# A change to a kernel

A Trainium2 kernel in raw Bass. Each change is traced through the code before it is run; then its result is given, and at the end why.

## The inputs

From the reference program:

~~~python
D_MODEL = 2048
BATCH = 1
SEQ = 512
DEPTH = 1
CHUNK = 64
N_PREV_CHUNKS = 8
BAND = N_PREV_CHUNKS + 1
REL_CLIP = 128
A_HEADS = 8
A_HEAD_DIM = 128
A_WIDTH = A_HEADS * A_HEAD_DIM
LRU_WIDTH = 512
LRU_BLOCKS = 8
LRU_BLOCK_DIM = LRU_WIDTH // LRU_BLOCKS
CONV_WIDTH = 4
LRU_C = 8.0
N_MEM = 256
C_HEADS = 4
C_HEAD_DIM = 128
C_WIDTH = C_HEADS * C_HEAD_DIM
MIX_WIDTH = A_WIDTH + LRU_WIDTH + C_WIDTH
IN_WIDTH = 3 * A_WIDTH + 2 * LRU_WIDTH + C_WIDTH
N_BRANCHES = 3
PEER_HEADS = 8
N_KEYS = 128
N_EXPERTS = N_KEYS * N_KEYS
PEER_QDIM = 256
PEER_HALF = PEER_QDIM // 2
PEER_TOPK = 16
TOK_BLOCK = 128
EPS = 1e-6
NEG = -1e30
kernel_name = "hybrid_chunk_attn_rglru_memxattn_peer"
~~~

The reference program's inputs, by name, type and shape:

~~~text
x: float32 [1, 512, 2048]
mem: float32 [1, 256, 2048]
norm1_g: float32 [2048]
w_in: float32 [2048, 4608]
attn_q_norm_g: float32 [128]
attn_k_norm_g: float32 [128]
rel_bias: float32 [8, 257]
conv_w: float32 [4, 512]
conv_b: float32 [512]
lru_wa: float32 [8, 64, 64]
lru_ba: float32 [512]
lru_wx: float32 [8, 64, 64]
lru_bx: float32 [512]
lru_lambda: float32 [512]
mem_norm_g: float32 [2048]
w_mem_kv: float32 [2048, 1024]
xq_norm_g: float32 [128]
xk_norm_g: float32 [128]
w_gate: float32 [2048, 6144]
b_gate: float32 [6144]
w_branch: float32 [2048, 2048]
w_o: float32 [2048, 2048]
norm2_g: float32 [2048]
w_peer_q: float32 [2048, 2048]
peer_keys: float32 [8, 2, 128, 128]
peer_u: float32 [16384, 2048]
peer_v: float32 [16384, 2048]
~~~

## The kernel

This version passes the check below. Parts that the changes do not touch are left out, as marked.

~~~python
from contextlib import ExitStack
import concourse.bass as bass
import numpy as np
from concourse import mybir
F32 = mybir.dt.float32
U32 = mybir.dt.uint32
F32R = mybir.dt.float32r
ALU = mybir.AluOpType
ACT = mybir.ActivationFunctionType
AX_X = mybir.AxisListType.X
P = 128
D = 2048
KC = D // P
S = 512
# ... lines 15 to 18 left out
HA = 8
HC = 4
DH = 128
LC = 4
# ... lines 23 to 26 left out
PH = 8
NKEYS = 128
TOPK = 16
JG = 8
NG = NKEYS // JG
ND = S - P
TG = TT - 1
TB = 32
# ... lines 35 to 41 stand in the diff
SCALE = float(DH) ** -0.5
SLOTS = 4
T_MK = 0
T_MV = T_MK + HC
T_LRU = T_MV + 4
T_QK = T_LRU + 2 * LC
N_QK = 2 * HA + HC
T_V = T_QK + N_QK
T_MIX = T_V + 8
T_WO = T_MIX + 4 * KC
T_PQ = T_WO + KC
# ... lines 53 to 59 stand in the diff
        self.eng, self.sem, self.start, self.n, self.turn, self.per = eng, sem, 0, 0, None, 0
    def loop(self, turn, per, first=0):
        self.start, self.n, self.turn, self.per = self.start + self.n - first * per, 0, turn, per
    def end(self, turns):
        assert self.n == self.per, (self.n, self.per)
        self.start, self.n, self.turn = self.start + turns * self.per, 0, None
    def did(self, ins):
        ins.then_inc(self.sem, 1)
        self.n += 1
        return self.n
    def wait(self, n=None):
        n = self.start + (self.n if n is None else n)
        self.eng.wait_ge(self.sem, n if self.turn is None else self.turn * self.per + n)
def hybrid_block(nc, x_t, mem_t, g1, g2, gmem, head_g, w_memk, w_memv, w_qk, w_lru_in, w_v, rel_rev,
                 lru_w, lru_vec, w_mix, b_gate, w_o, w_pq, keys, w_exp, u_rows, v_rows, out_t):
    ctx = ExitStack()
    with ctx:
        def sb(name, shape, dt=F32):
            return ctx.enter_context(nc.sbuf_tensor(name, shape, dt))
        def sem(name):
            return ctx.enter_context(nc.semaphore(name))
# ... lines 81 to 85 left out
        bgate = sb("bgate", [P, 3 * KC])
# ... lines 87 to 94 left out
        QM, KV, QC, GL, XL = 0, 4096, 12288, 14336, 16384
        MK, MV, TZ, Z = 18448, 19472, 20496, 22544
        base = -(-nc.sbuf_base // 64) * 64
        def place(name, kib, dims, dt=F32):
            return nc.alloc_sbuf_tensor_at(name, [P, *dims], dt, offset=base + int(kib * 1024))
        xT = place("xT", 0, [KC, S])
        hT = place("hT", 32, [KC, S])
        ring = [place(f"ring{i}", 64 + 8 * i, [16, P]) for i in range(SLOTS)]
        arena = place("arena", 96, [Z + 4096])
        p_hi = place("p_hi", 80, [16, P], F32R)
# ... lines 105 to 110 stand in the diff
        h_lo = place("h_lo", 112, [KC, S], F32R)
        h_tok = place("h_tok", 32, [KC, S])[:, :, ND:]
        g_acc = place("g_acc", 112, [KC, S])[:, :, ND:]
        wt = [place(f"wt{i}", 80 + 16 * i, [NKEYS, TB]) for i in range(2)]
        ohA = [place(f"ohA{i}", 165 + 4 * i, [HT, P]) for i in range(2)]
        ohB = [place(f"ohB{i}", 173 + 4 * i, [HT, P]) for i in range(2)]
        gel_first = place("gel_first", 144, [JG, ND])
        act_hi = place("act_hi", 144, [JG, ND], F32R)
        act_lo = place("act_lo", 156, [JG, ND], F32R)
        wg = place("wg", 168, [NTB, JG, TB])
        gel = [place(f"gel{i}", 180 + 1.5 * i, [ND]) for i in range(2)]
        grow = [place(f"grow{i}", 183 + 8 * i, [D]) for i in range(2)]
        g_idx = place("g_idx", 200.5, [PAIRS], U32)
# ... lines 124 to 126 left out
        g_col = [place(f"g_col{i}", 202.5 + i / 16, [1], U32) for i in range(2)]
        ident_r = place("ident_r", 203, [P], F32R)
        def at(offset, *dims):
            n = int(np.prod(dims))
            v = arena[:, offset:offset + n]
            if len(dims) == 1:
                return v
            names = "abcd"[:len(dims)]
            return v.rearrange(f"p ({' '.join(names)}) -> p {' '.join(names)}", **dict(zip(names[1:], dims[1:])))
# ... lines 136 to 138 left out
        qT = at(QM, HA, S)
        kT = at(KV, HA, S)
        vA = at(KV + 4096, TT, HA * DH)
        qkc = at(QC, HC, S)
        gl = at(GL, LC, S)
# ... lines 144 to 151 left out
        ig = at(XL, LC, S)
        la = at(TZ + 1024, S)
        lr = at(TZ + 1536, S)
        tb = at(TZ, HA, 2 * P)
        s_at = [P * q * (q + 1) // 2 for q in range(TT + 1)]
        s_sb = [at(Z + s_at[TT] * e, s_at[TT]) for e in range(2)]
        pT = [at(Z + 2 * s_at[TT] + (0, 512, 896, 1152)[kt], (TT - kt) * P) for kt in range(TT)]
        pTc = [at(Z + 2 * s_at[TT] + 512 * kt, S) for kt in range(MT)]
        qs = [at(XL + 512 * e, S) for e in range(2)]
# ... lines 161 to 167 stand in the diff
        h2 = [at(Z + 1536 + 512 * i, S) for i in range(2)]
        kys = at(QC, 2 * PH, NKEYS)
        qp = at(GL, SLOTS, S)
        sc = at(XL, SLOTS, TT, NKEYS)
# ... lines 172 to 186 left out
        bank = [ctx.enter_context(nc.psum_tensor(f"bank{i}", [P, S], F32)) for i in range(8)]
# ... lines 188 to 191 left out
        tile_done = sem("tile_done")
# ... lines 193 to 195 left out
        norm_ss = sem("norm_ss")
        norm_rt = sem("norm_rt")
        mem_h, h_ready = sem("mem_h"), sem("h_ready")
        h_made, h_high = sem("h_made"), sem("h_high")
# ... lines 200 to 205 stand in the diff
        lin_copied, v_copied = sem("lin_copied"), sem("v_copied")
        xl_zero = sem("xl_zero")
        lw_zero, lw_in = sem("lw_zero"), sem("lw_in")
        lam_abs, lam_exp, sp_ok = sem("lam_abs"), sem("lam_exp"), sem("sp_ok")
# ... lines 210 to 226 left out
        at_a, at_c = Attention("band"), Attention("cross")
        gate_ok, y_used, merged_ok = sem("gate_ok"), sem("y_used"), sem("merged_ok")
# ... lines 229 to 232 left out
        split_hi, split_lo = sem("split_hi"), sem("split_lo")
        keys_in, pq_copied, pq_scores, sc_copied, sc_free = (
            sem("keys_in"), sem("pq_copied"), sem("pq_scores"), sem("sc_copied"), sem("sc_free"))
        g_shift, g_exp, route_ok, route_tr, route_copied = (
            sem("g_shift"), sem("g_exp"), sem("route_ok"), sem("route_tr"), sem("route_copied"))
        ident_ok, tok_mm, tok_copied = sem("ident_ok"), sem("tok_mm"), sem("tok_copied")
        acc_zero, gath_col, gath_free, gath_gelu, gath_act = (
# ... lines 240 to 245 stand in the diff
        wg_in, u_gelu, act_part, act_ok, y_added = (
            sem("wg_in"), sem("u_gelu"), sem("act_part"), sem("act_ok"), sem("y_added"))
        out_done = sem("out_done")
        wait_held, pool_held = sem("wait_held"), sem("pool_held")
# ... lines 250 to 269 left out
        def _(sync):
            def load(tile, src, turn=None, per=0):
                if tile >= SLOTS or turn is not None:
                    n = tile - SLOTS + 1
                    sync.wait_ge(tile_done, n if turn is None else turn * per + n)
                slot = ring[tile % SLOTS][:, :, :].rearrange("p a b -> p (a b)")
                sync.dma_start(slot, src).then_inc(slot_in[tile % SLOTS], 16)
            def row(w, n):
                return w[bass.ds(n, 1)].rearrange("a p n -> p (a n)")
# ... lines 279 to 286 left out
            def load_half(slot, src):
                sync.dma_start(ring[slot][:, :, :].rearrange("p a b -> p (a b)"), src).then_inc(pair_in[slot], 16)
            for k in range(2):
                sync.wait_ge(tile_done, T_MV + k + 1)
                load_half(k, w_lru_in[k])
            def load_pairs(w, split, first, turns):
                with sync.Fori(0, turns) as t:
                    for k in range(2):
                        sync.wait_ge(quarter_lo, 8 * t + 4 * (split + k + 1))
                        load_half(k, row(w, 2 * t + first + k))
# ... lines 297 to 317 stand in the diff
                sync.dma_start(ring[m_slot][:, :, :].rearrange("p a b -> p (a b)"), src).then_inc(raw_in[m_slot], 16)
            for m_slot in range(2):
                sync.wait_ge(quarter_lo, 4 * (S_WO + KC - 1 + m_slot))
                sync.dma_start(ring[m_slot][:, :, :].rearrange("p a b -> p (a b)"), w_pq[m_slot]).then_inc(raw_in[m_slot], 16)
            with sync.Fori(1, PH) as t:
                for m_slot in range(2):
                    load_raw(2 * t + m_slot, row(w_pq, 2 * t + m_slot))
            for q in range(JG + 2):
                m_slot = q % 2
                load_raw(2 * PH + q, w_exp[q])
            with sync.Fori(0, NTB // 2) as t:
                for b in range(2):
# ... lines 330 to 345 stand in the diff
                for q in range(16):
                    m_slot = q % 2
                    load_raw(16 * g + 2 * PH + q, row(w_exp, 16 * g + q))
            for b in range(4):
# ... lines 350 to 353 left out
        def _(pool):
# ... lines 355 to 362 left out
            def low_part(slot, number):
                for q in range(4):
                    part = slice(4 * q, 4 * q + 4)
                    pool.wait_ge(quarter_hi, 4 * number + q + 1)
                    nc.gpsimd.tensor_tensor(p_lo[:, part, :], ring[slot][:, part, :], p_hi[:, part, :].bitcast(F32),
                                            ALU.subtract).then_inc(quarter_lo, 1)
# ... lines 369 to 372 left out
            pool.wait_ge(lru_ok, LC)
            pool.wait_ge(head_ok, HC + N_QK)
            pool.wait_ge(v_copied, MT + 2 * TT)
            def stage(a, heads, q_of, v_of, v_tiles):
                def q_stage(h, e):
                    nc.gpsimd.tensor_copy(qs[e], q_of[:, bass.ds(h, 1), :].rearrange("p a s -> p (a s)")).then_inc(a.staged_q, 1)
                def v_stage(h, e):
                    nc.gpsimd.tensor_copy(vs[e][:, 0:v_tiles, :], v_of[:, :, bass.ds(h * DH, DH)]).then_inc(a.staged_v, 1)
# ... lines 381 to 383 left out
                with pool.Fori(0, heads // 2 - 1) as t:
                    for e in range(2):
                        pool.wait_ge(a.scores, TT * (2 * t + e + 1))
                        q_stage(2 * t + e + 2, e)
                        pool.wait_ge(a.mixed, 2 * t + e + 1)
                        v_stage(2 * t + e + 2, e)
# ... lines 390 to 398 stand in the diff
                pool.wait_ge(x2_ok, c + 1)
                pool.wait_ge(x2_sum, c + 1)
                xk = xT[:, bass.ds(c, 1), :].rearrange("p a s -> p (a s)")
                nc.gpsimd.tensor_tensor(sqx, xk, xk, ALU.mult).then_inc(x2_sq, 1)
                pool.wait_ge(x2_sq, c + 1)
                nc.gpsimd.tensor_tensor(sumsq, sumsq, sqx, ALU.add).then_inc(x2_sum, 1)
            with pool.Fori(0, KC // 2 - 1) as t:
                for k in range(2):
                    low_part(1 - k, 2 * t + S_WO + 1 + k)
                    add_square(2 * t + k)
            low_part(1, S_WO + KC - 1)
            for c in (KC - 2, KC - 1):
                add_square(c)
            with pool.Fori(0, PH + JG // 2) as t:
                for b in range(2):
# ... lines 414 to 428 stand in the diff
                return nc.scalar.activation(out, in_, func, **kw)
            for dst, src in ((vecs[:, 0:KC], g1), (vecs[:, KC:2 * KC], g2), (vecs[:, 2 * KC:], gmem),
                             (hgain[:, :], head_g), (bgate[:, :], b_gate), (lvec[:, :, :], lru_vec)):
# ... lines 432 to 442 left out
            f(rt[0][:, 0:MEM], bank[6][:, 0:MEM], ACT.Sqrt, scale=1.0 / D, bias=eps[:, 0:1]).then_inc(norm_rt, 1)
# ... lines 444 to 446 left out
            def head_root(n, width, number):
                act_e.wait_ge(head_ss, number)
                f(rt[n % 2][:, 0:width], bank[4 + n % 2][:, 0:width], ACT.Sqrt, scale=1.0 / DH,
                  bias=eps[:, 0:1]).then_inc(head_rt, 1)
            for k in range(HC):
                act_e.wait_ge(tile_done, T_MK + k + 1)
# ... lines 453 to 462 left out
            act_e.wait_ge(head_ok, HC)
            f(rt[0], bank[6][:, :], ACT.Sqrt, scale=1.0 / D, bias=eps[:, 0:1]).then_inc(norm_rt, 1)
            for c in range(KC):
                act_e.wait_ge(h_made, c + 1)
                f(norm_hi[:, c, :], hT[:, c, :]).then_inc(h_high, 1)
            act_e.wait_ge(tile_done, T_MV + 4)
            for m in range(MT):
                f(mv[:, m, :], bank[2 + m][:, :]).then_inc(v_copied, 1)
            def high_part(slot, number, tiles, used, quarters=range(4)):
                act_e.wait_ge(pair_in[slot], 16 * tiles)
                for q in quarters:
                    if q < 3:
                        act_e.wait_ge(part_used, 3 * number + q - 2)
                    else:
                        act_e.wait_ge(tile_done, used)
                    part = slice(4 * q, 4 * q + 4)
                    f(p_hi[:, part, :], ring[slot][:, part, :]).then_inc(quarter_hi, 1)
# ... lines 480 to 516 left out
            def heads(t, first):
                for k in range(4):
                    act_e.wait_ge(tile_done, 4 * t + T_QK + k + 1)
                    f(head_place(t, k), bank[k][:, :]).then_inc(acc_copied, 1)
                    act_e.wait_ge(head_ss, 4 * t + k + HC - 1)
# ... lines 522 to 524 left out
                    act_e.wait_ge(head_ok, 4 * t + k + HC - 1)
# ... lines 526 to 533 left out
            act_e.wait_ge(lru_ok, LC)
            act_e.wait_ge(rel_out, 16)
            act_e.dma_start(tb, bass.AP(rel_dram, P - 1, [[HA * EXT - 1, P], [EXT, HA], [1, 2 * P]])).then_inc(bias_in, 16)
            for half in range(2):
                for n in range(3):
                    two_ahead(T_V + 4 * half + n)
                act_e.wait_ge(tile_done, T_V + 4 * half + 4)
# ... lines 541 to 544 left out
            def attention(a, heads, tiles, s_of, exp_in, turned_ps, dst, scale):
                def exps(h, e):
                    for q in range(TT):
                        act_e.wait_ge(a.shifted, TT * h + q + 1)
                        f(s_of(e, q), exp_in(e, q), ACT.Exp, bias=nmax[:, e, q:q + 1], scale=scale,
                          accum_out=ssum[:, e, q:q + 1]).then_inc(a.exped, 1)
                def copies(h, e, more):
                    act_e.wait_ge(a.mixed, h)
                    for kt in range(tiles):
                        act_e.wait_ge(a.turned, tiles * h + (tiles if kt else 1))
                        f(dst[kt], turned_ps[kt]).then_inc(a.probsT, 1)
                    if more:
                        exps(h + 2, e)
                in_pairs(act_e, heads, exps, copies)
# ... lines 559 to 579 stand in the diff
            f(rt2, bank[6][:, :], ACT.Sqrt, scale=1.0 / D, bias=eps[:, 0:1]).then_inc(norm_rt, 1)
            for c in range(KC):
                act_e.wait_ge(h2_made, c + 1)
                f(h_hi[:, c, :], h2[c % 2]).then_inc(h2_hi, 1)
            def high(n, b, free):
                act_e.wait_ge(raw_in[b], 16 * (n // 2) + 16)
                if free:
                    act_e.wait_ge(tile_done, n + T_PQ - 1)
                f(w_hi[b][:, :, :], ring[b][:, :, :]).then_inc(split_hi, 1)
# ... lines 589 to 591 left out
            def queries(t):
                for k in range(4):
                    act_e.wait_ge(tile_done, 4 * t + T_PQ + k + 1)
# ... lines 595 to 600 left out
            def high_in_turn(t, k):
                b = k % 2
                act_e.wait_ge(raw_in[b], 32 * t + 16 * (k // 2 + 1) + 16)
                act_e.wait_ge(tile_done, 4 * t + T_PQ + k + 1)
                f(w_hi[b][:, :, :], ring[b][:, :, :]).then_inc(split_hi, 1)
# ... lines 606 to 610 left out
            for q in range(JG):
                act_e.wait_ge(tile_done, T_EXP + q + 1)
                f(gel_first[:, q, :], bank[q % 4][:, 0:ND], ACT.Gelu_apprx_tanh).then_inc(u_gelu, 1)
                if q < JG - 2:
                    high(2 * PH + q + 2, q % 2, True)
            act_e.wait_ge(g_shift, 1)
            gv = route[:, 2, :, :, :].rearrange("p m h k -> p (m h k)")
            f(gv, gv, ACT.Exp).then_inc(g_exp, 1)
            for k in range(3):
                act_e.wait_ge(route_tr, k + 1)
                f(routeT[:, k, :], bank[4 + k][:, 0:ND]).then_inc(route_copied, 1)
# ... lines 622 to 635 stand in the diff
                    if q < JG:
                        act_e.wait_ge(act_ok, JG * g + max(q - 1, 0))
                        f(gel[q % 2][:, :], bank[q % 4][:, 0:ND], ACT.Gelu_apprx_tanh).then_inc(u_gelu, 1)
                    if not (last and q >= 14):
                        act_e.wait_ge(raw_in[q % 2], 128 * g + 16 * (PH + q // 2 + 1) + 16)
                        f(w_hi[q % 2][:, :, :], ring[q % 2][:, :, :]).then_inc(split_hi, 1)
            experts(0, False, range(JG, 16))
            with act_e.Fori(1, NG // 2) as g:
                experts(g, False)
            act_e.wait_ge(gath_free, 2 + PAIRS)
# ... lines 646 to 650 left out
        def _(dve):
            v = nc.vector
            st = Steps(dve, dve_step)
# ... lines 654 to 658 left out
            st.wait()
            for c in range(KC):
                v.scalar_tensor_tensor(out=memT[:, c, :], in0=memT[:, c, :], scalar=vecs[:, 2 * KC + c:2 * KC + c + 1],
                                       in1=rt[0][:, 0:MEM], op0=ALU.mult, op1=ALU.mult).then_inc(mem_h, 1)
            dve.wait_ge(rel_in, 16)
            v.tensor_copy(rext[:, 0:P - 1], rext[:, P - 1:P].to_broadcast([HA, P - 1])).then_inc(rel_filled, 1)
            lam = lvec[:, 7, :]
            v.scalar_tensor_tensor(out=sp[:, 0, :], in0=lam, scalar=-1.0, in1=lam, op0=ALU.mult, op1=ALU.max).then_inc(lam_abs, 1)
            def head_norm(n, dst, width, gain, number):
                dve.wait_ge(head_rt, number)
                r = rt[n % 2][:, 0:width]
                st.did(v.reciprocal(r, r))
                st.wait()
# ... lines 672 to 677 left out
            st.wait()
# ... lines 679 to 703 left out
            for k in range(LC):
# ... lines 705 to 707 left out
                for tap in range(1, TAPS):
                    ins = v.scalar_tensor_tensor(out=xc[:, k, :], in0=xl[:, k, tap:tap + S], scalar=lvec[:, tap, k:k + 1],
# ... lines 710 to 747 left out
            def attention(a, heads, scores, s_of, dst, steps):
                def step(h, e, more):
                    for q in range(TT):
                        dve.wait_ge(a.exped, TT * h + q + 1)
                        st.did(v.reciprocal(rinv[:, e, q:q + 1], ssum[:, e, q:q + 1]))
                        st.wait()
                        v.tensor_scalar(s_of(e, q), s_of(e, q), rinv[:, e, q:q + 1], None, ALU.mult).then_inc(a.probs, 1)
# ... lines 755 to 757 left out
                    v.tensor_scalar(dst[:, bass.ds(h, 1), :].rearrange("p a s -> p (a s)"), bank[7][:, :], 1.0, None,
                                    ALU.mult).then_inc(a.out, 1)
# ... lines 760 to 768 left out
            def band_scores(h, e):
                if not isinstance(h, int):
                    dve.wait_ge(at_a.turned, TT * (h - 1))
                for q in range(TT):
# ... lines 773 to 775 left out
                    row = band_s(e, q)
# ... lines 777 to 779 left out
                    v.scalar_tensor_tensor(
                        out=row[:, near:w], in0=bank[q][:, near:w], scalar=SCALE,
                        in1=tb[:, bass.ds(h, 1), 2 * P - (w - near):].rearrange("p a b -> p (a b)"),
                        op0=ALU.mult, op1=ALU.add).then_inc(at_a.taken, 1)
                    if near:
                        st.wait()
                    dve.wait_ge(at_a.taken, TT * h + q + 1)
                    st.did(v.reduce_max(smax[:, e, q:q + 1], row, AX_X))
                    st.wait()
                    v.tensor_scalar(nmax[:, e, q:q + 1], smax[:, e, q:q + 1], -1.0, None, ALU.mult).then_inc(at_a.shifted, 1)
            def cross_scores(h, e):
                for q in range(TT):
                    dve.wait_ge(at_c.scores, TT * h + q + 1)
                    st.did(v.reduce_max(smax[:, e, q:q + 1], bank[q][:, 0:MEM], AX_X))
                    st.wait()
# ... lines 795 to 816 stand in the diff
                    dve.wait_ge(tile_done, 4 * t + T_WO + k + 1)
                    xk = xT[:, bass.ds(4 * t + k, 1), :].rearrange("p a s -> p (a s)")
                    v.tensor_tensor(xk, xk, bank[k][:, :], ALU.add).then_inc(x2_ok, 1)
            dve.wait_ge(norm_rt, 3)
            step(v.reciprocal(rt2, rt2))
            for c in range(KC + 1):
                if c < KC:
                    if c >= 2:
                        dve.wait_ge(h2_ready, c - 1)
                    v.scalar_tensor_tensor(out=h2[c % 2], in0=xT[:, c, :], scalar=vecs[:, KC + c:KC + c + 1],
                                           in1=rt2, op0=ALU.mult, op1=ALU.mult).then_inc(h2_made, 1)
# ... lines 828 to 833 left out
            dve.sem_inc(sc_free, 4)
            def best16(groups):
                def pause():
                    st.wait()
                    dve.sem_inc(wait_held, 1)
                dve.sem_inc(wait_held, 1)
# ... lines 840 to 850 left out
            with dve.Fori(0, PH // 2) as t:
                st.loop(t, 2 * (15 * TT + 12))
                for e in range(2):
                    for side in range(2):
# ... lines 855 to 857 left out
                        dve.sem_inc(sc_free, 1)
# ... lines 859 to 871 left out
                    st.wait()
                    for side, dst in ((0, ires), (1, jres)):
                        st.did(v.reduce_sum(dst.rearrange("p m k -> p (m k)"), pick[:, side, :, :], AX_X))
                    st.wait()
# ... lines 876 to 878 left out
                    st.wait()
# ... lines 880 to 882 left out
            v.tensor_tensor(gv, gv, gmx.unsqueeze(2).to_broadcast([P, TT * PH, TOPK]), ALU.subtract).then_inc(g_shift, 1)
# ... lines 884 to 886 left out
            v.tensor_tensor(gv, gv, grec.unsqueeze(2).to_broadcast([P, TT * PH, TOPK]), ALU.mult).then_inc(route_ok, 1)
# ... lines 888 to 891 left out
            dve.sem_inc(gath_free, 2)
# ... lines 893 to 895 left out
            def one_hots(t, first):
                for q in range(4):
# ... lines 898 to 902 left out
                    for n in range(HT):
                        tok = TB * t + HT * q + n
                        ins = v.tensor_scalar(ohB[q % 2][:, n, :], iota[:, :], routeT[:, 1, bass.ds(tok, 1)],
                                              routeT[:, 2, bass.ds(tok, 1)], ALU.is_equal, ALU.mult)
                    ins.then_inc(oh_b, 1)
            one_hots(0, True)
            with dve.Fori(1, NTB) as t:
                one_hots(t, False)
            def low(b, number):
# ... lines 912 to 919 stand in the diff
                row = grow[q % 2][:, :].rearrange("p (a n) -> p a n", a=KC)
                v.scalar_tensor_tensor(out=row, in0=row, scalar=1.0, in1=h_tok, op0=ALU.mult, op1=ALU.mult,
                                       accum_out=g_dot[:, bass.ds(16 * g + q, 1)]).then_inc(gath_free, 1)
            def gather_add(g, q):
                dve.wait_ge(gath_in[q % 2], 128 * g + 16 * (q // 2) + 16)
                dve.wait_ge(gath_free, 16 * g + q + 2)
# ... lines 926 to 967 stand in the diff
            v.tensor_tensor(g_act[:, :], g_act[:, :], g_w[:, :], ALU.mult).then_inc(gath_act, 1)
            dve.wait_ge(gath_act, 1)
            dve.wait_ge(acc_zero, 1)
            with dve.Fori(NG // 2, NG - 1) as g:
                experts(g, False, gather_add)
            experts(NG - 1, True, gather_add)
            for b in range(4):
                dve.wait_ge(tail_tr, b + 1)
                v.tensor_tensor(xT[:, 4 * b:4 * b + 4, ND:], xT[:, 4 * b:4 * b + 4, ND:],
                                bank[b][:, :].rearrange("p (a n) -> p a n", a=4), ALU.add).then_inc(tail_added, 1)
        @block.tensor
        def _(pe):
            def mm(out, lhsT, rhs, start=True, stop=True):
                return nc.tensor.matmul(out, lhsT, rhs, start=start, stop=stop)
            def project(n, out, rhs, turn=None, per=0, ks=range(KC), inc=True):
# ... lines 983 to 985 left out
                if inc:
                    ins.then_inc(tile_done, 1)
            def head_sum(n, width, number):
                pe.wait_ge(head_sq, number)
                mm(bank[4 + n % 2][:, 0:width], ones[:, :], sq[n % 2][:, 0:width]).then_inc(head_ss, 1)
# ... lines 991 to 1006 left out
            pe.wait_ge(head_rt, HC - 2)
            head_sum(HC - 1, MEM, HC)
            pe.wait_ge(acc_copied, HC)
            pe.wait_ge(head_sq, HC)
# ... lines 1011 to 1018 left out
            def split_mm(out, wh, wl, rh, rl, start, stop):
                mm(out, wh, rh, start=start, stop=False)
                mm(out, wh, rl, start=False, stop=False)
                return mm(out, wl, rh, start=False, stop=stop)
            def project_split(number, out, r_hi, r_lo, between=None):
                for q in range(4):
                    pe.wait_ge(quarter_lo, 4 * number + q + 1)
                    for c in range(4 * q, 4 * q + 4):
                        ins = split_mm(out, p_hi[:, c, :], p_lo[:, c, :], r_hi[:, c, :], r_lo[:, c, :], c == 0, c == KC - 1)
                    ins.then_inc(part_used if q < 3 else tile_done, 1)
                    if q == 0 and between is not None:
                        between()
# ... lines 1031 to 1076 left out
            def band_scores(h, e):
                pe.wait_ge(at_a.staged_q, h + 1)
                pe.wait_ge(at_a.taken, TT * h)
                for q in range(TT):
                    mm(bank[q][:, 0:(q + 1) * P], qs[e][:, q * P:(q + 1) * P],
                       kT[:, bass.ds(h, 1), 0:(q + 1) * P].rearrange("p a s -> p (a s)")).then_inc(at_a.scores, 1)
            def cross_scores(h, e):
                pe.wait_ge(at_c.staged_q, h + 1)
                pe.wait_ge(at_c.exped, TT * h)
                for q in range(TT):
                    mm(bank[q][:, 0:MEM], qs[e][:, q * P:(q + 1) * P],
                       mk[:, bass.ds(h, 1), :].rearrange("p a s -> p (a s)")).then_inc(at_c.scores, 1)
            def attention(a, heads, scores, turn, tiles, mix):
                def step(h, e, more):
                    pe.wait_ge(a.probsT, tiles * h)
# ... lines 1092 to 1098 left out
                    for kt in range(tiles):
                        pe.wait_ge(a.probsT, tiles * h + kt + 1)
# ... lines 1101 to 1109 left out
            def cross_turn(e, q):
                for kt in range(MT):
                    ins = nc.tensor.transpose(bank[4 + kt][:, q * P:(q + 1) * P], cross_s(e, q)[:, kt * P:(kt + 1) * P],
                                              ident[:, :])
                    if q == TT - 1:
                        ins.then_inc(at_c.turned, 1)
            attention(at_a, HA, band_scores, band_turn, TT,
                      lambda e, kt: mm(bank[7][:, kt * P:], vs[e][:, kt, :], pT[kt], start=(kt == 0), stop=(kt == TT - 1)))
            pe.wait_ge(at_a.out, HA)
# ... lines 1119 to 1137 stand in the diff
                    pe.wait_ge(x2_ok, 4 * t)
                    project_split(4 * t + S_WO + k, bank[k][:, :], h_hi, h_lo)
            pe.wait_ge(x2_sum, KC + 1)
            mm(bank[6][:, :], ones[:, :], sumsq).then_inc(norm_ss, 1)
            pe.wait_ge(keys_in, 16)
            def scores(n, k):
                pe.wait_ge(pq_copied, n + 1)
                for m in range(TT):
                    ins = mm(bank[4 + k][:, m * P:(m + 1) * P], qp[:, k, m * P:(m + 1) * P],
                             kys[:, bass.ds(n, 1), :].rearrange("p a n -> p (a n)"))
                ins.then_inc(pq_scores, 1)
            def queries(t, first):
                for k in range(4):
# ... lines 1151 to 1160 left out
                    ins.then_inc(tile_done, 1)
# ... lines 1162 to 1166 left out
            pe.wait_ge(pq_copied, 2 * PH)
# ... lines 1168 to 1172 left out
            def u_products(g):
                for j in range(JG):
                    b = j % 2
                    pe.wait_ge(split_lo, 16 * g + 2 * PH + j + 1)
                    pe.wait_ge(u_gelu, JG * g + max(j - 3, 0))
# ... lines 1178 to 1180 left out
                    ins.then_inc(tile_done, 1)
# ... lines 1182 to 1184 left out
            pe.wait_ge(sc_copied, 2 * PH)
# ... lines 1186 to 1191 left out
            pe.wait_ge(u_gelu, JG)
            def tables(t, first):
                for q in range(4):
                    pe.wait_ge(oh_a, 4 * t + q + 1)
                    pe.wait_ge(oh_b, 4 * t + q + 1)
                    for b in (2 * q, 2 * q + 1):
                        if not first:
                            pe.wait_ge(tab_copied, 8 * t + b - 7)
                        for n in range(4):
                            row = 4 * (b % 2) + n
                            ins = mm(bank[b][:, n * P:(n + 1) * P], ohA[q % 2][:, row, :], ohB[q % 2][:, row, :])
                        ins.then_inc(tab_mm, 1)
            tables(0, True)
# ... lines 1205 to 1211 stand in the diff
                        pe.wait_ge(split_lo, 16 * g + 2 * PH + JG + c // 2 + 1)
                    pe.wait_ge(y_added, KC * g + max(c - 3, 0))
                    for j in range(JG):
                        if c == 0:
# ... lines 1216 to 1228 stand in the diff
                if c % 4 == 3:
                    ins.then_inc(tail_tr, 1)
def stationary(w):
    k, n = w.shape
# ... lines 1233 to 1276 left out
~~~

## The check

Each version is built for the chip and then run in the instruction-level simulator with its race detector on. The run must end, and the outputs must be finite and agree with the reference within bounds. A version can fail by a data race, a semaphore race, a deadlock, NaN or inf, wrong values, a read of memory that it has not written, or a refusal by the build. The simulator fills memory that was never written with NaN and refuses most reads of bytes that still belong to an earlier tile. The race detector takes semaphore waits and drains, with what follows from them, as order. Queue order serves between TensorE's matmuls and transposes, except in the row-tile case below; on another engine it does not order a compute instruction's write after an earlier compute instruction's read, whatever the distance. It also counts as data races, when nothing orders them, two engines on one PSUM bank and 32-partition quadrant, reads included; two matmuls from different row tiles of one tiling mode into one bank and quadrant; and two Pool instructions in which different Q7 cores both read or both write the same 16 partitions, the cores being counted from each operand's start partition. A wait on an engine's compute instruction covers its earlier compute instructions. Most reads of SBUF or PSUM bytes last written under another tensor's name are refused, padding included.

## Change 1, to the kernel above

~~~diff
--- before.py
+++ after.py
@@ -35,7 +35,6 @@
 NTB = ND // TB
 HT = TB // 4
 PAIRS = PH * TOPK
-EARLY = 4
 EPS = 1e-6
 NEG = -1e30
 LOWEST = -3.0e38
@@ -53,7 +52,7 @@
 S_QK = T_QK - T_LRU
 S_V = T_V - T_LRU
 S_MIX = T_MIX - T_LRU
-S_WO = S_MIX + 3 * KC
+S_WO = T_WO - T_LRU
 T_EXP = T_PQ + 2 * PH
 class Steps:
     def __init__(self, eng, sem):
@@ -105,6 +104,9 @@
         p_lo = place("p_lo", 88, [16, P], F32R)
         norm_hi = place("norm_hi", 0, [KC, S], F32R)
         norm_lo = place("norm_lo", 32, [KC, S], F32R)
+        mix_hi = [place("mix_hi_a", 160, [12, S], F32R), place("mix_hi_b", 190.25, [4, S], F32R)]
+        mix_lo = [place("mix_lo_a", 96, [HA, S], F32R), place("mix_lo_b", 152, [LC, S], F32R),
+                  place("mix_lo_c", 144, [HC, S], F32R)]
         w_hi = [place(f"w_hi{i}", 80 + 16 * i, [16, P], F32R) for i in range(2)]
         w_lo = [place(f"w_lo{i}", 88 + 16 * i, [16, P], F32R) for i in range(2)]
         h_hi = place("h_hi", 32, [KC, S], F32R)
@@ -161,7 +163,9 @@
         vs = [at(XL + 1024 + 512 * e, TT, DH) for e in range(2)]
         merged = at(KV, KC, S)
         sig = at(Z, 3, S)
-        prod = at(Z + 1536, 3, S)
+        branches = [qT[:, k, :] for k in range(HA)] + [gl[:, k, :] for k in range(LC)] + [qkc[:, k, :] for k in range(HC)]
+        branch_hi = [mix_hi[k // 12][:, k % 12, :] for k in range(KC)]
+        branch_lo = [mix_lo[w][:, k, :] for w, n in enumerate((HA, LC, HC)) for k in range(n)]
         sumsq = at(Z, S)
         sqx = at(Z + 512, S)
         rt2 = at(Z + 1024, S)
@@ -200,6 +204,7 @@
         pair_in = [sem(f"pair_in{i}") for i in range(2)]
         quarter_hi, quarter_lo = sem("quarter_hi"), sem("quarter_lo")
         part_used = sem("part_used")
+        branch_high, branch_ready = sem("branch_high"), sem("branch_ready")
         x_back, m_hi_ok, m_ready = sem("x_back"), sem("m_hi_ok"), sem("m_ready")
         acc_copied = sem("acc_copied")
         head_sq, head_ss, head_rt, head_ok = sem("head_sq"), sem("head_ss"), sem("head_rt"), sem("head_ok")
@@ -240,6 +245,7 @@
             sem("acc_zero"), sem("gath_col"), sem("gath_free"), sem("gath_gelu"), sem("gath_act"))
         gath_in = [sem(f"gath_in{i}") for i in range(2)]
         tail_tr, tail_added = sem("tail_tr"), sem("tail_added")
+        first_weighed, first_hi = sem("first_weighed"), sem("first_hi")
         oh_a, oh_b = sem("oh_a"), sem("oh_b")
         tab_mm, tab_copied = sem("tab_mm"), sem("tab_copied")
         tab_out = [sem(f"tab_out{i}") for i in range(2)]
@@ -297,21 +303,13 @@
             load_pairs(w_lru_in, 0, 2, LC - 1)
             load_pairs(w_qk, S_QK - 2, 0, N_QK // 2)
             load_pairs(w_v, S_V - 2, 0, 4)
-            with sync.Fori(0, KC) as c:
-                sync.wait_ge(quarter_lo, 12 * c + 4 * S_MIX)
-                load_half(0, row(w_mix, 4 * c))
-                sync.wait_ge(tile_done, 4 * c + T_MIX)
-                load_half(1, row(w_mix, 4 * c + 1))
-                for k in range(2):
-                    sync.wait_ge(quarter_lo, 12 * c + 4 * (S_MIX + k + 1))
-                    load_half(k, row(w_mix, 4 * c + 2 + k))
-            sync.wait_ge(quarter_lo, 4 * S_WO)
-            load_half(0, w_o[0])
+            load_pairs(w_mix, S_MIX - 2, 0, 2 * KC)
+            for k in range(2):
+                sync.wait_ge(quarter_lo, 4 * (S_WO - 1 + k))
+                load_half(k, w_o[k])
             sync.wait_ge(tile_done, T_WO - 1)
             for q in range(4):
                 sync.dma_start(xT[:, 4 * q:4 * q + 4, :], x_t[:, 4 * q:4 * q + 4, :]).then_inc(x_back, 16)
-            sync.wait_ge(tile_done, T_WO)
-            load_half(1, w_o[1])
             load_pairs(w_o, S_WO, 2, KC // 2 - 1)
             def load_raw(m, src):
                 sync.wait_ge(split_lo, m - 1)
@@ -330,16 +328,15 @@
                     sync.wait_ge(tab_copied, 16 * t + 8 * b + 8)
                     sync.dma_start(table_dram[bass.ds(2 * t + b, 1)].rearrange("a p n -> p (a n)"),
                                    wt[b][:, :, :].rearrange("p a b -> p (a b)")).then_inc(tab_out[b], 16)
-            for b in range(2):
-                sync.wait_ge(tab_out[b], 16 * (NTB // 2))
             def load_tables(g):
                 sync.dma_start(wg[:, :, :, :].rearrange("p a b c -> p a (b c)"),
                                table_dram[:, :, bass.ds(JG * TB * g, JG * TB)].rearrange("t p n -> p t n")
                                ).then_inc(wg_in, 16)
-            load_tables(0)
             for q in range(JG + 2, 16):
                 m_slot = q % 2
                 load_raw(2 * PH + q, w_exp[q])
+            for b in range(2):
+                sync.wait_ge(tab_out[b], 16 * (NTB // 2))
             with sync.Fori(1, NG) as g:
                 sync.wait_ge(act_ok, JG * g)
                 load_tables(g)
@@ -390,9 +387,9 @@
             stage(at_a, HA, qT, vA, TT)
             pool.wait_ge(at_a.mixed, HA)
             stage(at_c, HC, qkc, mv, MT)
-            with pool.Fori(0, KC) as c:
-                for slot, k in ((1, 1), (0, 2), (0, 3)):
-                    low_part(slot, 3 * c + S_MIX + k)
+            with pool.Fori(0, 2 * KC) as t:
+                for k in range(2):
+                    low_part(1 - k, 2 * t + S_MIX + 1 + k)
             pool.wait_ge(merged_ok, KC)
             nc.gpsimd.memset(sumsq, 0.0).then_inc(x2_sum, 1)
             def add_square(c):
@@ -414,15 +411,25 @@
                     pool.wait_ge(split_hi, 2 * t + b + 1)
                     nc.gpsimd.tensor_tensor(w_lo[b][:, :, :], ring[b][:, :, :], w_hi[b][:, :, :].bitcast(F32),
                                             ALU.subtract).then_inc(split_lo, 1)
-            for number, rows in enumerate((u_rows, v_rows)):
-                with pool.Fori(0, PAIRS // 2) as t:
-                    for b in range(2):
-                        pool.wait_ge(gath_free, 2 * t + b + 1 + number * PAIRS)
-                        nc.gpsimd.tensor_copy(g_col[b][:, :], g_idx[:, bass.ds(2 * t + b, 1)]).then_inc(gath_col, 1)
-                        pool.wait_ge(gath_col, 2 * t + b + 1 + number * PAIRS)
-                        pool.sem_inc(pool_held, 1)
-                        pool.indirect_dma_start(grow[b][:, :], None, rows, bass.IndirectOffsetOnAxis(g_col[b][:, :], 0)
-                                                ).then_inc(gath_in[b], 16)
+            def gather(number, rows, t):
+                for b in range(2):
+                    pool.wait_ge(gath_free, 2 * t + b + 1 + number * PAIRS)
+                    nc.gpsimd.tensor_copy(g_col[b][:, :], g_idx[:, bass.ds(2 * t + b, 1)]).then_inc(gath_col, 1)
+                    pool.wait_ge(gath_col, 2 * t + b + 1 + number * PAIRS)
+                    pool.sem_inc(pool_held, 1)
+                    pool.indirect_dma_start(grow[b][:, :], None, rows, bass.IndirectOffsetOnAxis(g_col[b][:, :], 0)
+                                            ).then_inc(gath_in[b], 16)
+            gather(0, u_rows, 0)
+            pool.wait_ge(u_gelu, JG)
+            with pool.Fori(0, NTB // 2) as t:
+                for b in range(2):
+                    pool.wait_ge(tab_copied, 16 * t + 8 * b + 8)
+                    part = gel_first[:, :, bass.ds(TB * (2 * t + b), TB)]
+                    nc.gpsimd.tensor_tensor(part, part, wt[b][:, 0:JG, :], ALU.mult).then_inc(first_weighed, 1)
+            with pool.Fori(1, PAIRS // 2) as t:
+                gather(0, u_rows, t)
+            with pool.Fori(0, PAIRS // 2) as t:
+                gather(1, v_rows, t)
         @block.scalar
         def _(act_e):
             def f(out, in_, func=ACT.Copy, **kw):
@@ -559,21 +566,21 @@
             attention(at_a, HA, TT, band_s, band_s, t_ps, pT, 1.0)
             attention(at_c, HC, MT, cross_s, lambda e, q: bank[q][:, 0:MEM], [bank[4][:, :], bank[5][:, :]], pTc, SCALE)
             with act_e.Fori(0, KC) as c:
-                for b in range(3):
-                    slot, tiles = ((1, 1), (0, 2), (0, 3))[b]
-                    high_part(slot, 3 * c + S_MIX + b + 1, 2 * c + S_MIX // 2 + tiles, 4 * c + T_MIX + b + 1)
-                    act_e.wait_ge(tile_done, 4 * c + T_MIX + b + 1)
-                    if b == 0:
-                        act_e.wait_ge(merged_ok, c)
-                    f(sig[:, b, :], bank[b][:, :], ACT.Sigmoid, bias=bgate[:, bass.ds(KC * b + c, 1)]
-                      ).then_inc(gate_ok, 1)
+                for b in range(4):
+                    high_part((b + 1) % 2, 4 * c + S_MIX + b + 1, 2 * c + (S_MIX + b + 1) // 2 + 1, 4 * c + T_MIX + b + 1)
+                    if b < 3:
+                        act_e.wait_ge(tile_done, 4 * c + T_MIX + b + 1)
+                        if b == 0:
+                            act_e.wait_ge(merged_ok, c)
+                        f(sig[:, b, :], bank[b][:, :], ACT.Sigmoid, bias=bgate[:, bass.ds(KC * b + c, 1)]
+                          ).then_inc(gate_ok, 1)
             for c in range(KC):
                 act_e.wait_ge(merged_ok, c + 1)
                 f(h_hi[:, c, :], merged[:, c, :]).then_inc(m_hi_ok, 1)
             with act_e.Fori(0, KC // 2 - 1) as t:
                 for k in range(2):
-                    high_part(1 - k, 2 * t + S_WO + 1 + k, t + (S_MIX + 4 * KC) // 2 + 1 + k, 2 * t + T_WO + k + 1)
-            high_part(1, S_WO + KC - 1, (S_MIX + 4 * KC + KC) // 2, T_WO + KC - 1)
+                    high_part(1 - k, 2 * t + S_WO + 1 + k, t + (S_WO + 1 + k) // 2 + 1, 2 * t + T_WO + k + 1)
+            high_part(1, S_WO + KC - 1, (S_WO + KC) // 2, T_WO + KC - 1)
             act_e.wait_ge(tile_done, T_WO)
             act_e.dma_start(kys, keys).then_inc(keys_in, 16)
             act_e.wait_ge(norm_ss, 3)
@@ -622,14 +629,18 @@
             with act_e.Fori(0, NTB // 2) as t:
                 for b in range(2):
                     act_e.wait_ge(tab_out[b], 16 * t)
+                    act_e.wait_ge(first_weighed, 2 * t)
                     for q in range(8):
                         act_e.wait_ge(tab_mm, 16 * t + 8 * b + q + 1)
                         f(wt[b][:, :, 4 * q:4 * q + 4].rearrange("p j t -> p t j"),
                           bank[q][:, :].rearrange("p (t j) -> p t j", t=4)).then_inc(tab_copied, 1)
-            for b in range(2):
-                act_e.wait_ge(tab_out[b], 16 * (NTB // 2))
-            for m in range(2 * PH + JG, 2 * PH + JG + 2):
-                high(m, m % 2, True)
+            act_e.wait_ge(tab_out[0], 16 * (NTB // 2))
+            high(2 * PH + JG, 0, True)
+            act_e.wait_ge(first_weighed, NTB)
+            for j in range(JG):
+                f(act_lo[:, j, :], gel_first[:, j, :]).then_inc(first_hi, 1)
+            act_e.wait_ge(tab_out[1], 16 * (NTB // 2))
+            high(2 * PH + JG + 1, 1, True)
             def experts(g, last, steps=range(16)):
                 for q in steps:
                     act_e.wait_ge(tile_done, 16 * g + T_EXP + q + 1)
@@ -795,22 +806,34 @@
                     v.tensor_scalar(nmax[:, e, q:q + 1], smax[:, e, q:q + 1], -SCALE, None, ALU.mult).then_inc(at_c.shifted, 1)
             attention(at_a, HA, band_scores, band_s, qT, TT + 2)
             attention(at_c, HC, cross_scores, cross_s, qkc, TT)
-            with dve.Fori(0, KC) as c:
-                st.loop(c, 1)
+            dve.wait_ge(at_c.out, HC)
+            for k in range(KC):
+                v.tensor_copy(branch_hi[k], branches[k]).then_inc(branch_high, 1)
+            for k in range(KC):
+                dve.wait_ge(branch_high, k + 1)
+                v.tensor_tensor(branch_lo[k], branches[k], branch_hi[k].bitcast(F32), ALU.subtract).then_inc(branch_ready, 1)
+            def merge(c):
                 dve.wait_ge(tile_done, 4 * c + T_MIX + 4)
                 for b in range(3):
                     dve.wait_ge(gate_ok, 3 * c + b + 1)
-                    v.tensor_tensor(prod[:, b, :], sig[:, b, :], bank[3 + b][:, :], ALU.mult).then_inc(y_used, 1)
+                    v.tensor_tensor(sig[:, b, :], sig[:, b, :], bank[3 + b][:, :], ALU.mult).then_inc(y_used, 1)
                 dve.wait_ge(y_used, 3 * c + 3)
-                st.did(v.tensor_tensor(prod[:, 0, :], prod[:, 0, :], prod[:, 1, :], ALU.add))
+                st.did(v.tensor_tensor(sig[:, 0, :], sig[:, 0, :], sig[:, 1, :], ALU.add))
                 st.wait()
-                v.tensor_tensor(merged[:, bass.ds(c, 1), :].rearrange("p a s -> p (a s)"), prod[:, 0, :], prod[:, 2, :],
+                v.tensor_tensor(merged[:, bass.ds(c, 1), :].rearrange("p a s -> p (a s)"), sig[:, 0, :], sig[:, 2, :],
                                 ALU.add).then_inc(merged_ok, 1)
-                st.end(KC)
-            for c in range(KC):
+            def merged_low(c):
                 dve.wait_ge(m_hi_ok, c + 1)
                 v.tensor_tensor(h_lo[:, c, :], merged[:, c, :], h_hi[:, c, :].bitcast(F32), ALU.subtract
                                 ).then_inc(m_ready, 1)
+            with dve.Fori(0, KC - 1) as c:
+                st.loop(c, 1)
+                merge(c)
+                st.end(KC - 1)
+            for c in range(KC - 1):
+                merged_low(c)
+            merge(KC - 1)
+            merged_low(KC - 1)
             dve.wait_ge(x_back, 64)
             with dve.Fori(0, KC // 4) as t:
                 for k in range(4):
@@ -912,8 +935,12 @@
                 dve.wait_ge(split_hi, number)
                 v.tensor_tensor(w_lo[b][:, :, :], ring[b][:, :, :], w_hi[b][:, :, :].bitcast(F32), ALU.subtract
                                 ).then_inc(split_lo, 1)
-            for m in range(2 * PH + JG, 2 * PH + JG + 2):
-                low(m % 2, m + 1)
+            low(0, 2 * PH + JG + 1)
+            for j in range(JG):
+                dve.wait_ge(first_hi, j + 1)
+                v.tensor_tensor(act_hi[:, j, :], gel_first[:, j, :], act_lo[:, j, :].bitcast(F32), ALU.subtract
+                                ).then_inc(act_ok, 1)
+            low(1, 2 * PH + JG + 2)
             dve.wait_ge(tok_copied, 4)
             def dot(g, q):
                 dve.wait_ge(gath_in[q % 2], 128 * g + 16 * (q // 2) + 16)
@@ -926,42 +953,34 @@
                 row = grow[q % 2][:, :].rearrange("p (a n) -> p a n", a=KC)
                 v.scalar_tensor_tensor(out=g_acc, in0=row, scalar=g_act[:, bass.ds(16 * g + q - PAIRS, 1)], in1=g_acc,
                                        op0=ALU.mult, op1=ALU.add).then_inc(gath_free, 1)
-            def weigh(g, q, gelu):
+            def weigh(g, q):
                 prod = gel[q % 2][:, :]
-                v.tensor_tensor(prod.rearrange("p (a b) -> p a b", a=NTB), gelu.rearrange("p (a b) -> p a b", a=NTB),
+                v.tensor_tensor(prod.rearrange("p (a b) -> p a b", a=NTB), prod.rearrange("p (a b) -> p a b", a=NTB),
                                 wg[:, :, q, :], ALU.mult).then_inc(act_part, 1)
-                dve.wait_ge(act_part, 2 * JG * g + 2 * q + 1)
+                dve.wait_ge(act_part, 2 * JG * (g - 1) + 2 * q + 1)
                 v.tensor_copy(act_hi[:, q, :], prod).then_inc(act_part, 1)
-                dve.wait_ge(act_part, 2 * JG * g + 2 * q + 2)
+                dve.wait_ge(act_part, 2 * JG * (g - 1) + 2 * q + 2)
                 v.tensor_tensor(act_lo[:, q, :], prod, act_hi[:, q, :].bitcast(F32), ALU.subtract).then_inc(act_ok, 1)
             def add_outputs(g, q):
                 dve.wait_ge(tile_done, 16 * g + T_EXP + q + 1)
                 for c in (2 * (q - JG), 2 * (q - JG) + 1):
                     v.tensor_tensor(xT[:, c, 0:ND], xT[:, c, 0:ND], bank[4 + c % 4][:, 0:ND], ALU.add).then_inc(y_added, 1)
             def experts(g, last, gathered):
-                dve.wait_ge(wg_in, 16 * g + 16)
+                dve.wait_ge(wg_in, 16 * g)
                 for q in range(16):
                     if q < JG:
                         dve.wait_ge(u_gelu, JG * g + q + 1)
-                        weigh(g, q, gel[q % 2][:, :])
+                        weigh(g, q)
                     else:
                         add_outputs(g, q)
                     if not (last and q >= 14):
                         low(q % 2, 16 * g + q + 2 * PH + 3)
                     gathered(g, q)
-            for n in range(EARLY):
-                dot(0, n)
-            dve.wait_ge(wg_in, 16)
-            dve.wait_ge(u_gelu, JG)
-            for q in range(JG):
-                if q >= 2:
-                    dve.wait_ge(act_ok, q - 1)
-                weigh(0, q, gel_first[:, q, :])
             for q in range(JG, 16):
                 add_outputs(0, q)
                 low(q % 2, q + 2 * PH + 3)
-                for n in range(EARLY + (16 - EARLY) * (q - JG) // JG, EARLY + (16 - EARLY) * (q - JG + 1) // JG):
-                    dot(0, n)
+                dot(0, 2 * (q - JG))
+                dot(0, 2 * (q - JG) + 1)
             with dve.Fori(1, NG // 2) as g:
                 experts(g, False, dot)
             dve.wait_ge(gath_gelu, 1)
@@ -1119,19 +1138,21 @@
             attention(at_c, HC, cross_scores, cross_turn, MT,
                       lambda e, kt: mm(bank[7][:, :], vs[e][:, kt, :], pTc[kt], start=(kt == 0), stop=(kt == MT - 1)))
             pe.wait_ge(at_c.out, HC)
-            branch = ([qT[:, k, :] for k in range(HA)], [gl[:, k, :] for k in range(LC)], [qkc[:, k, :] for k in range(HC)])
             with pe.Fori(0, KC) as c:
                 for b in range(3):
                     pe.wait_ge(gate_ok, 3 * c)
-                    project_split(3 * c + S_MIX + b, bank[b][:, :], norm_hi, norm_lo)
+                    project_split(4 * c + S_MIX + b, bank[b][:, :], norm_hi, norm_lo)
                 pe.wait_ge(y_used, 3 * c)
-                pe.wait_ge(pair_in[1], 32 * c + 16 * (S_MIX // 2 + 2))
-                n = 0
-                for b, parts in enumerate(branch):
-                    for k, part in enumerate(parts):
-                        ins = mm(bank[3 + b][:, :], ring[1][:, n, :], part, start=(k == 0), stop=(k == len(parts) - 1))
-                        n += 1
-                ins.then_inc(tile_done, 1)
+                pe.wait_ge(branch_ready, KC)
+                first = (0, HA, HA + LC, KC)
+                for n in range(KC):
+                    if n % 4 == 0:
+                        pe.wait_ge(quarter_lo, 16 * c + 4 * (S_MIX + 3) + n // 4 + 1)
+                    b = 2 if n >= first[2] else int(n >= first[1])
+                    ins = split_mm(bank[3 + b][:, :], p_hi[:, n, :], p_lo[:, n, :], branch_hi[n], branch_lo[n],
+                                   n == first[b], n + 1 == first[b + 1])
+                    if n % 4 == 3:
+                        ins.then_inc(part_used if n < KC - 1 else tile_done, 1)
             pe.wait_ge(m_ready, KC)
             with pe.Fori(0, KC // 4) as t:
                 for k in range(4):
@@ -1205,7 +1226,7 @@
             with pe.Fori(1, NTB) as t:
                 tables(t, False)
             pe.wait_ge(tab_copied, 8 * NTB)
-            def v_products(g):
+            def v_products(g, a_hi, a_lo):
                 for c in range(KC):
                     b = (c // 2) % 2
                     if c % 2 == 0:
@@ -1216,13 +1237,13 @@
                             pe.wait_ge(act_ok, JG * g + j + 1)
                         part = JG * (c % 2) + j
                         ins = split_mm(bank[4 + c % 4][:, 0:ND], w_hi[b][:, part, :], w_lo[b][:, part, :],
-                                       act_hi[:, j, :], act_lo[:, j, :], j == 0, j == JG - 1)
+                                       a_hi[:, j, :], a_lo[:, j, :], j == 0, j == JG - 1)
                     if c % 2:
                         ins.then_inc(tile_done, 1)
-            v_products(0)
+            v_products(0, act_lo, act_hi)
             with pe.Fori(1, NG) as g:
                 u_products(g)
-                v_products(g)
+                v_products(g, act_hi, act_lo)
             pe.wait_ge(gath_free, 2 + 2 * PAIRS)
             for c in range(KC):
                 ins = nc.tensor.transpose(bank[c // 4][:, (c % 4) * P:(c % 4 + 1) * P], g_acc[:, c, :], ident[:, :])
~~~

### Trace

1. The diff, hunk by hunk:
- `EARLY` goes; `S_WO` becomes 100 (T_MIX 44, T_WO 108, T_LRU 8, S_MIX 36).
- New F32R tensors `mix_hi` at 160 and 190.25 KiB, `mix_lo` at 96, 152, 144.
- `prod` goes; the `branches`, `branch_hi`, `branch_lo` lists arrive.
- Semaphores `branch_high`, `branch_ready`, `first_weighed`, `first_hi`.
- SP: all `w_mix` through `load_pairs`; `w_o` waits; `load_tables(0)` removed; `tab_out` waits moved.
- Pool: low parts of 64 mix tiles; `gather` split; a new weighing of `gel_first` by `wt[b][:, 0:JG, :]`.
- ACT: four `high_part` per c; waits on `first_weighed`; `act_lo` written from `gel_first`.
- DVE: branch splits, `merge`/`merged_low`, `act_hi` by subtraction, changed `act_part` and `wg_in` counts.
- PE: branch products by `split_mm` into banks 3 to 5; `v_products` takes its operands.

2. Addresses. `arena` starts at 96 KiB, so qT is 96-112, KV 112-144, qkc 144-152, gl 152-160, XL from 160, Z 184.0625. `mix_hi_a` takes 160-184, `sig` 184.0625-190.0625, `mix_hi_b` 190.25-198.25, so none of the three overlap. `mix_lo_a/b/c` lie exactly on qT, gl and qkc in the order of `branches`. Each `branch_lo[k]` reads arena bytes and overwrites only those, after `dve.wait_ge(branch_high, k + 1)`. PE reads only the mix names after `branch_ready` KC.

3. Does `branch_hi` overwrite something live (qs, vs, mk, mv, tb, s_sb, pTc)? `dve.wait_ge(at_c.out, HC)` waits for the last copy from bank 7. That copy follows the mixing matmuls, whose inputs are the staged and transposed tiles, so the Pool, ACT and PE readers are behind it.

4. Mix tile numbering. Number 4c+36+b; the ACT call for b handles number 4c+37+b. With c=0 the `pair_in` counts are 19, 20, 20, 21 for slots 1, 0, 1, 0. Number 37 is the 19th odd tile and 38 the 20th even one, which agrees. `part_used` 3·number+q-2 is the previous tile's quarter q. At c=15, b=3 the number is 100 = S_WO, and `used` is 60+44+4 = 108 = T_WO. Pool ends at 2·31+36+2 = 100. SP loads `w_o[0]` after quarter_lo 396 (number 98, the last in slot 0) and `w_o[1]` after 400. The last `w_o` count, (100+16)//2 = 58, fits number 115.

5. Can the mix loop deadlock? For tile 3 of c, PE needs number 4c+39, made by ACT at b=2 before that gate's sigmoid. At b=3 ACT waits for PE's parts of that tile, and PE waits only for `y_used` 3c, already given by the previous merge. For c=15 DVE runs `merged_low(0..14)`, which needs `m_hi_ok` 15; ACT reaches it after `merged_ok` 15. Then `merge(15)` releases ACT's last copy. No cycle forms.

6. `sig` in place: ACT rewrites it after `merged_ok` c, and the final add waits for `y_used` and `st.wait()`. `Steps` runs 15 turns, then one static step, so the count continues by one. ACT writes `h_hi` (32-64, over `norm_lo`) only after it waited for tile_done 108. PE group bounds are 0, 8, 12, 16 on banks 3, 4, 5, each with its own start and stop.

7. The first expert group. `wt[0]` is 80-96 KiB, `wt[1]` 96-112. `w_hi[0]` is 80-88 and `w_hi[1]` 96-104. A row of `wt` is 32·4 = 128 bytes, so Pool's `wt[b][:, 0:JG, :]` reads the first 1 KiB: 80-81 KiB for b=0.

8. Turn order in the table loop, NTB/2 = 6 turns. Pool waits for `tab_copied` 16t+8b+8 and increments `first_weighed` to 2t+b+1. ACT, before rewriting `wt[b]` in turn t, waits for `first_weighed` 2t. At t=0 that is 0; at t=3 it is 6, all of turns 0 to 2; at t=5 it is 10, all of turns 0 to 4. Rewrites inside the loop are closed. Turn 5's reads, counts 11 and 12, are not covered by any wait inside the loop.

9. What follows the loop on ACT? `act_e.wait_ge(tab_out[0], 16 * (NTB // 2))`, then `high(2 * PH + JG, 0, True)`, and only afterwards `act_e.wait_ge(first_weighed, NTB)`. So `f(w_hi[0][:, :, :], ring[0]...)` writes 80-88 KiB while ACT has seen `first_weighed` 10 at most. Pool's turn 5, b=0 reads 80-81 KiB and is increment 11.

10. Does another wait order that read before that write?
- `tab_out[0]` ≥ 96 comes from SP's DMA, issued on `tab_copied` 88; Pool's reading waits on the same 88 and is a sibling, not an ancestor.
- `high(24, 0, True)` waits for `raw_in[0]` 16·12+16 = 208. That load was issued in `for q in range(JG + 2)`, ahead of the table loop.
- It also waits for tile_done 24+124-1 = 147, given in `u_products(0)`, before the tables.
- Turn 5, b=1 waits for `first_weighed` 10 and for `tab_mm`; PE's `tables` waits on `oh_a`, `oh_b` and `tab_copied`, none following from Pool's weighing.
No edge leads from Pool's read to ACT's write. Two engines touch 80-81 KiB, one writing, unordered.

11. Would timing hide it? Pool's 256 elements per partition probably finish during ACT's eight copies for b=1 and the DMA's roughly 2 µs receipt, as the Trainium skill gives that fixed cost in its DMA page. Values would then be right, but between two engines the detector takes only semaphore waits and drains, with what follows from them, as order. The skill's overview page says engines are unsynchronised and meet only through semaphores.

12. `wt[1]`: `high(25, 1)` comes after `first_weighed` 12, so 96-97 KiB is safe. DVE's `low(0, 25)` writes `w_lo[0]`, 88-96, which is `wt[0]` rows 64 to 127 and is not read by Pool.

13. Remaining places. `act_lo` (156-168) overlaps `ohA` at 165; ACT writes it after `first_weighed` 12, which implies all tables copied and so all `tab_mm`. `act_hi` in place over `gel_first` waits for `first_hi`; hi and lo swap names and `v_products(0, act_lo, act_hi)` matches. `act_part` starts at 2·JG·(g-1) and `wg_in` needs 16g with loads from g=1: both consistent. Pool gathers 0 and 1 need only the initial `gath_free` 2; later ones follow `dot`, 16 of them in q = 8..15. SP's `load_raw(26)` waits for split_lo 25, given by `low(0, 25)`; no cycle there.

14. Weighing: the mix part closes in every count. One fault was found, and it stands in program order on every schedule: ACT's write of `w_hi[0]` against Pool's last read of `wt[0]`. Nothing certain precedes it, so a data race report is the forecast.

Verdict before the run: it fails with a data race (chance of passing: 5 in 100).

### Result

The version failed with a data race.

~~~text
RaceCondition: Single-core race (core 0)
WRITE(w_hi0_65) without proper synchronization with prior op READ(wt0_73) which is Pool instruction #570, but this WRITE is only synchronized with Pool instructions through #569.
Prior Instruction I-883 :  PL TensorTensor out=[dt.float32@gel_first_79_set:R[Pool_tmp_890][[3072, 128], [384, 8], [1, 32]]] in=[dt.float32@gel_first_79_set:R[Pool_tmp_890][[3072, 128], [384, 8], [1, 32]], dt.float32@wt0_73_set:[[4096, 128], [1, 256]]] op=AluOpType.mult  update:S[first_weighed]++1
Current Instruction I-2162 : ACT Activation wait:S[tile_done]>=147 out=[dt.float32r@w_hi0_65_set:[[2048, 128], [1, 2048]]] in=[dt.float32@ring0_51_set:[[2048, 128], [1, 2048]], 0, 1, 0] func=ActivationFunctionType.Copy  update:S[split_hi]++1
~~~

## Trying a fix

Steps 9 and 10 found this fault. The message's write is `high(2 * PH + JG, 0, True)` with `tile_done` 147; Pool #570 is increment 11 of `first_weighed`, reading `wt[0]`. ACT needs that count, `NTB - 1`, before its first `high`; increment 12 concerns only `wt[1]`.

~~~diff
--- before.py
+++ after.py
@@ -636,4 +636,5 @@
                           bank[q][:, :].rearrange("p (t j) -> p t j", t=4)).then_inc(tab_copied, 1)
             act_e.wait_ge(tab_out[0], 16 * (NTB // 2))
+            act_e.wait_ge(first_weighed, NTB - 1)
             high(2 * PH + JG, 0, True)
             act_e.wait_ge(first_weighed, NTB)
~~~

The new wait puts all six Pool reads of `wt[0]` before ACT's write of `w_hi[0]`. The existing wait for 12 still guards `w_hi[1]`, `act_lo` and the reads of `gel_first`. A deadlock is not expected: Pool needs only `tab_copied` 88 for increment 11, which ACT has given in its loop. The remaining risk is a later fault, in the first group's split or in left-out lines, that this report hid. Chance of passing: 87 in 100.

The patched version passed the check.

The run confirms that the added wait removes the race and that no later fault shows in the check; the patched version was not run on a chip. The patch cures the fault and gives up only the overlap of ACT's `w_hi[0]` copy with Pool's last reads of `wt[0]`. "Pool needs only `tab_copied` 88" is false: it also needs `u_gelu` 8, the first gathers' `gath_free` and `gath_col`, and its earlier turns. "Increment 12 concerns only `wt[1]`" holds of the two table buffers alone: that instruction also reads and writes the last columns of `gel_first`. Moving the wait for `NTB` up would also serve.

## Why change 1 failed

The deciding rule is the check's: only semaphore waits and drains, with what follows from them, order two engines. The Trainium skill's big-picture page calls unsynchronised access to one memory a real hazard, so a chip is exposed too; whether the write would land early there is not run.

Before the change, SP's DMA was the printed reader of `wt[0]` in this stretch, so the waits on `tab_out` were enough. The change added Pool as a second reader of the same bytes, and a wait on one reader does not by itself cover the other.

The trace in hindsight. The forecast was right, and by the true cause. Steps 8 to 10 decided it.

Step 5 is false in "PE waits only for `y_used` 3c": the code also has `pe.wait_ge(branch_ready, KC)` and a `quarter_lo` wait in that stretch. Step 13 is false in "need only the initial `gath_free` 2": each gather also waits for `gath_col`, met by its own copy. Step 1 is loose in "low parts of 64 mix tiles": Pool's numbers in that loop run from 37 to 100, and number 100 is `w_o[0]`. Step 10's "none following from Pool's weighing" holds only for turn 5's reads, since `tab_copied` follows ACT's waits on the earlier counts. None of these alters the finding.

Step 3's "That copy follows the mixing matmuls" rests on left-out lines. Step 11's timing is a guess, not run. Step 12's finding that `wt[1]` is safe is borne out for the check by the patched version, which keeps that order.

To carry over. When a change adds a reader on another engine to a buffer whose bytes are written again later, under the same name or another, check that each such write is ordered after the new reader's last earlier read of those bytes, by a wait or by what follows from one. Waits that guard only the rewrites inside a loop leave the last turn's reads uncovered.
